# A change to a kernel

A Trainium2 kernel in raw Bass. Each change is traced through the code before it is run; then its result is given, and at the end why.

## The reference

~~~python
import math
import jax
import jax.numpy as jnp
from jax import lax
import numpy as np
D_MODEL = 2048
BATCH = 1
SEQ = 512
DEPTH = 1
CHUNK = 64
D_RNN = D_MODEL
LRU_HEADS = 8
LRU_BLOCK = D_RNN // LRU_HEADS
LRU_C = 8.0
CONV_W = 4
D_POOL = D_MODEL // 2
POOL_WINDOWS = (2, 4, 8, 16)
POOL_GROUPS = len(POOL_WINDOWS)
POOL_GW = D_POOL // POOL_GROUPS
N_BRANCH = 2
D_IN = 2 * D_RNN + D_POOL + N_BRANCH * D_MODEL
D_FF = 5632
FFN_CONV_W = 3
N_ADA = 6
EPS = 1e-6
kernel_name = "hybrid_rglru_pool_streaming_trunk"
def rms_norm(x, g):
    xf = x.astype(jnp.float32)
    y = xf * lax.rsqrt(jnp.mean(xf * xf, axis=-1, keepdims=True) + EPS)
    return (y * g.astype(jnp.float32)).astype(x.dtype)
def causal_dwconv(x, w, b):
    k_w = w.shape[0]
    s = x.shape[1]
    xp = jnp.pad(x, ((0, 0), (k_w - 1, 0), (0, 0)))
    y = b
    for k in range(k_w):
        y = y + xp[:, k:k + s] * w[k]
    return y
def _lru_combine(left, right):
    a1, b1 = left
    a2, b2 = right
    return a1 * a2, a2 * b1 + b2
def rg_lru(x, wa, ba, wx, bx, lam):
    bsz, s, _ = x.shape
    xh = x.reshape(bsz, s, LRU_HEADS, LRU_BLOCK)
    r = jax.nn.sigmoid((jnp.einsum('bshi,hij->bshj', xh, wa).reshape(bsz, s, D_RNN) + ba).astype(jnp.float32))
    i = jax.nn.sigmoid((jnp.einsum('bshi,hij->bshj', xh, wx).reshape(bsz, s, D_RNN) + bx).astype(jnp.float32))
    log_a = LRU_C * r * jax.nn.log_sigmoid(lam.astype(jnp.float32))
    a = jnp.exp(log_a)
    inp = jnp.sqrt(-jnp.expm1(2.0 * log_a)) * (i * x.astype(jnp.float32))
    _, h = lax.associative_scan(_lru_combine, (a, inp), axis=1)
    return h.astype(x.dtype)
def multiscale_pool(x, w, b, scale):
    bsz, s, _ = x.shape
    xg = x.reshape(bsz, s, POOL_GROUPS, POOL_GW).astype(jnp.float32)
    pos = jnp.arange(s, dtype=jnp.float32)
    pooled = []
    for g, win in enumerate(POOL_WINDOWS):
        xi = xg[:, :, g]
        cs0 = jnp.pad(jnp.cumsum(xi, axis=1), ((0, 0), (1, 0), (0, 0)))
        upper = cs0[:, 1:]
        lower = jnp.pad(cs0[:, :s + 1 - win], ((0, 0), (win - 1, 0), (0, 0)))
        count = jnp.minimum(pos + 1.0, float(win))[None, :, None]
        pooled.append((upper - lower) / count - xi)
    p = jnp.stack(pooled, axis=2).astype(x.dtype)
    y = jnp.einsum('bsgc,gcd->bsgd', p, w).reshape(bsz, s, D_POOL) + b
    return y * scale
def setup_inputs(seed: int = 0) -> dict:
    key = jax.random.key(seed)
    ks = jax.random.split(key, 32)
    L, D = DEPTH, D_MODEL
    f32 = jnp.float32
    def nrm(k, shape, fan_in, mult=1.0):
        return jax.random.normal(k, shape, f32) * (mult * fan_in ** -0.5)
    def small(k, shape, s=0.02):
        return jax.random.normal(k, shape, f32) * s
    u = jax.random.uniform(ks[10], (L, D_RNN), f32, 0.9, 0.999)
    sig = u ** (1.0 / LRU_C)
    lam = jnp.log(sig) - jnp.log1p(-sig)
    return {
        "x": jax.random.normal(ks[0], (BATCH, SEQ, D), f32),
        "c": jax.random.normal(ks[1], (BATCH, D), f32),
        "ada_w": nrm(ks[2], (L, D, N_ADA * D), D, 0.5),
        "ada_b": small(ks[3], (L, N_ADA * D)),
        "norm_mix_g": 1.0 + small(ks[4], (L, D)),
        "w_in": nrm(ks[5], (L, D, D_IN), D),
        "b_in": small(ks[6], (L, D_IN)),
        "conv_w": nrm(ks[7], (L, CONV_W, D_RNN), CONV_W),
        "conv_b": small(ks[8], (L, D_RNN)),
        "lru_wa": nrm(ks[9], (L, LRU_HEADS, LRU_BLOCK, LRU_BLOCK), LRU_BLOCK),
        "lru_ba": small(ks[11], (L, D_RNN)),
        "lru_wx": nrm(ks[12], (L, LRU_HEADS, LRU_BLOCK, LRU_BLOCK), LRU_BLOCK),
        "lru_bx": small(ks[13], (L, D_RNN)),
        "lru_lambda": lam,
        "pool_w": nrm(ks[14], (L, POOL_GROUPS, POOL_GW, POOL_GW), POOL_GW),
        "pool_b": small(ks[15], (L, D_POOL)),
        "pool_scale": 1.0 + small(ks[16], (L, D_POOL), 0.1),
        "proj_a": nrm(ks[17], (L, D_RNN, D), D_RNN),
        "proj_b": nrm(ks[18], (L, D_POOL, D), D_POOL),
        "w_out": nrm(ks[19], (L, D, D), D),
        "norm_ffn_g": 1.0 + small(ks[20], (L, D)),
        "w_up": nrm(ks[21], (L, D, 2 * D_FF), D),
        "ffn_conv_w": nrm(ks[22], (L, FFN_CONV_W, 2 * D_FF), FFN_CONV_W),
        "ffn_conv_b": small(ks[23], (L, 2 * D_FF)),
        "w_down": nrm(ks[24], (L, D_FF, D), D_FF),
        "final_g": 1.0 + small(ks[25], (D,)),
    }
def reference(x, c, ada_w, ada_b, norm_mix_g, w_in, b_in, conv_w, conv_b,
              lru_wa, lru_ba, lru_wx, lru_bx, lru_lambda, pool_w, pool_b,
              pool_scale, proj_a, proj_b, w_out, norm_ffn_g, w_up, ffn_conv_w,
              ffn_conv_b, w_down, final_g):
    c_act = jax.nn.silu(c)
    for l in range(DEPTH):
        mod = c_act @ ada_w[l] + ada_b[l]
        sh1, sc1, gt1, sh2, sc2, gt2 = [m[:, None, :] for m in jnp.split(mod, N_ADA, axis=-1)]
        h = rms_norm(x, norm_mix_g[l]) * (1.0 + sc1) + sh1
        z = h @ w_in[l] + b_in[l]
        x_rnn, g_rnn, x_pool, g_br = jnp.split(
            z, [D_RNN, 2 * D_RNN, 2 * D_RNN + D_POOL], axis=-1)
        xr = causal_dwconv(x_rnn, conv_w[l], conv_b[l])
        ya = rg_lru(xr, lru_wa[l], lru_ba[l], lru_wx[l], lru_bx[l], lru_lambda[l])
        ya = ya * jax.nn.gelu(g_rnn)
        yb = multiscale_pool(x_pool, pool_w[l], pool_b[l], pool_scale[l])
        gate_a, gate_b = jnp.split(jax.nn.sigmoid(g_br), N_BRANCH, axis=-1)
        merged = gate_a * (ya @ proj_a[l]) + gate_b * (yb @ proj_b[l])
        x = x + gt1 * (merged @ w_out[l])
        h = rms_norm(x, norm_ffn_g[l]) * (1.0 + sc2) + sh2
        up = causal_dwconv(h @ w_up[l], ffn_conv_w[l], ffn_conv_b[l])
        u_act, u_lin = jnp.split(up, 2, axis=-1)
        x = x + gt2 * ((jax.nn.silu(u_act) * u_lin) @ w_down[l])
    return rms_norm(x, final_g)
_drawn_inputs = setup_inputs
def setup_inputs(seed=0):
    import zlib
    import numpy as np
    out = dict(_drawn_inputs(seed))
    spreads = {}
    factors = {'norm_mix_g': 8.0,
     'b_in': 4.934,
     'conv_b': 4.944,
     'lru_wa': 2.674,
     'lru_ba': 45.294,
     'lru_bx': 21.689,
     'pool_b': 22.136,
     'pool_scale': 3.803,
     'norm_ffn_g': 8.0,
     'ffn_conv_b': 8.0,
     'final_g': 2.718}
    for name, (base, spread) in spreads.items():
        noise = np.random.default_rng([zlib.crc32(name.encode()), seed]).standard_normal(out[name].shape)
        drawn = base * np.exp(spread * noise) if base else spread * noise
        out[name] = jnp.asarray(drawn.astype(out[name].dtype))
    for name, factor in factors.items():
        out[name] = (out[name] * factor).astype(out[name].dtype)
    return out
~~~

## The kernel

This version passes the check below. Parts that the changes do not touch are left out, as marked.

~~~python
import concourse.bass as bass
from concourse import mybir
from contextlib import ExitStack
F32 = mybir.dt.float32
F32R = mybir.dt.float32r
ALU = mybir.AluOpType
ACT = mybir.ActivationFunctionType
P = 128
KB = 1024
QT = 4
UC = 256
EPS = 1e-6
LRU_C = 8.0
WINDOWS = (2, 4, 8, 16)
PAD = 16
RAW, SPLIT = 4, 2
STAGE0 = 7
CHUNK = 2
STAGE = 4
MC = 512
class Steps:
    def __init__(self, sem):
        self.sem, self.n, self.i, self.per = sem, 0, None, 0
    def done(self, instruction):
        self.n += 1
        instruction.then_inc(self.sem, 1)
    def wait(self, engine):
        engine.wait_ge(self.sem, self.n if self.i is None else self.i * self.per + self.n)
    def loop(self, i, per):
        self.i, self.per, self.first = i, per, self.n
    def end(self, turns):
        assert self.n - self.first == self.per, (self.n - self.first, self.per)
        self.n = self.first + self.per * turns
        self.i = None
def trunk_kernel(nc, x, c, ada_w, ada_b, norm_mix_g, w_in, b_in, conv_w, conv_b, lru_wa, lru_ba, lru_wx,
                 lru_bx, lru_lambda, pool_w, pool_b, pool_scale, proj_a, proj_b, w_out, norm_ffn_g, w_up,
                 ffn_conv_w, ffn_conv_b, w_down, final_g, out):
    S, D = x.shape[1], x.shape[2]
    NT = D // P
    ST = S // P
    NQ = NT // QT
    DF = w_down.shape[1]
    GROUPS = DF // P // QT
    HEADS = lru_wa.shape[1]
    TAPS = conv_w.shape[1]
    PAIRS = NT // 2
    PT = pool_b.shape[1] // P
    GT, XP, GA, GB = NT, 2 * NT, 2 * NT + PT, 3 * NT + PT
# ... lines 49 to 51 left out
    U_PW = U_GB0 + NQ
    U_GB1 = U_PW + 2
    U_B = U_GB1 + NQ
    B_SEG = 6
    B_TURNS = 3
    EARLY = 2
    R_BLOCK = EARLY + 2 * B_TURNS
    U_B2 = U_B + 2 * B_SEG * B_TURNS
    U_R = U_B2 + 4
    R_SEG = 9
    R_HEADS = 4
    R_TURNS = HEADS // R_HEADS
    U_M = U_R + R_SEG * HEADS
    U_O = U_M + 8 * PAIRS
    U_F = U_O + 4 * PAIRS
    U_L = U_F + 16
    F_SEG = 24
    U_D = U_L + F_SEG * (GROUPS - 1)
    UNITS = U_D + 8
    TWO = R_TURNS
    def rows(w):
        return w.rearrange("(t p) n -> p t n", p=P)
# ... lines 74 to 80 left out
    resid_spill = nc.dram_tensor("resid_spill", (P, NT, S), F32, kind="Internal").ap()
    pool_spill = nc.dram_tensor("pool_spill", (P, NT, S), F32, kind="Internal").ap()
    def by_tile(v):
        return v.rearrange("a (t p) -> (a t) p", p=P)
    FT = 2 * DF // P
# ... lines 86 to 91 left out
    NP = len(packs)
    place, pack_rows, param_loads = {}, [], []
    for n, pack in enumerate(packs):
        at = 0
# ... lines 96 to 103 left out
    with ctx:
        def sem(name):
            return ctx.enter_context(nc.semaphore(name))
        base = -(-nc.sbuf_base // 64) * 64
        top = [0]
        def at(name, shape, dt, offset):
            size = 4
            for n in shape[1:]:
                size *= n
            top[0] = max(top[0], offset + size)
            return nc.alloc_sbuf_tensor_at(name, shape, dt, offset=base + offset)
        TILE = 4 * S
        PAIR = 2 * TILE
        A, B, B2, C = 0, 64 * KB, 96 * KB, 128 * KB
        col_hi = at("col_hi", [P, NT, S], F32R, A)
        col_lo = at("col_lo", [P, NT, S], F32R, A + 32 * KB)
# ... lines 120 to 125 left out
        xn = at("xn", [P, NT, S], F32, B)
# ... lines 127 to 160 left out
        W = Z1 + 7 * PAIR
        UNIT = 4 * QT * UC
# ... lines 163 to 165 left out
        K = W + (RAW + 2 * SPLIT) * UNIT
        par = at("par", [P, NP * P], F32, K)
        mod = at("mod", [P, 6 * NT], F32, K + 4 * NP * P)
# ... lines 169 to 173 left out
        small = {n: at(n, [P, NT], F32, K3 + 4 * NT * k) for k, n in enumerate(names)}
# ... lines 175 to 184 left out
        ps = ctx.enter_context(nc.psum_tensor("ps", [P, 8, S], F32))
        def col(name, t, n=1):
            if isinstance(t, int):
                return par[:, place[name] + t:place[name] + t + n]
            return par[:, bass.ds(t + place[name], n)]
        def cols(tensor, t, n=1):
            return tensor[:, t:t + n] if isinstance(t, int) else tensor[:, bass.ds(t, n)]
        SH1, SC1, GT1, SH2, SC2, GT2 = (k * NT for k in range(6))
# ... lines 193 to 202 left out
        mac0, shared0, reduced0, mod0_ready = sem("mac0"), sem("shared0"), sem("reduced0"), sem("mod0_ready")
        h_ready, h_hi, h_lo = sem("h_ready"), sem("h_hi"), sem("h_lo")
# ... lines 205 to 218 left out
        sum2, var2, std2, xn2_ready, h2_ready = sem("sum2"), sem("var2"), sem("std2"), sem("xn2_ready"), sem("h2_ready")
        h2_hi, h2_lo = sem("h2_hi"), sem("h2_lo")
        tap_ready, conv_ready, silu_ready = sem("tap_ready"), sem("conv_ready"), sem("silu_ready")
        uf_ready, u_hi_ready, u_lo_ready, down_added = sem("uf_ready"), sem("u_hi_ready"), sem("u_lo_ready"), sem("down_added")
        scaled_ready, turned, rows_ready = sem("scaled_ready"), sem("turned"), sem("rows_ready")
        sum3, var3, std3, rstd3 = sem("sum3"), sem("var3"), sem("std3"), sem("rstd3")
        rows_act, rows_dve, out_stored = sem("rows_act"), sem("rows_dve"), sem("out_stored")
        steps_v = sem("steps_v")
        first_blocks = [b for q in range(NQ) for b in (SC1 // QT + q, SH1 // QT + q)]
        LATER = GT1 // QT
        CH = NT // CHUNK
        QC = 2 * CH
        SHARE = {b: () if b < 2 else ((2, 3), (3, 4, 5))[b % 2] for b in range(2 * NQ)}
        def chunk_of(n):
            return n // CH, n % CH, n % CH in SHARE[n // CH]
        def summed(n):
            ours = sum(chunk_of(m)[2] for m in range(n + 1))
            return CHUNK * (n + 1 - ours), ours
        X_BEFORE = {2: 0, 4: 1, 6: 2, 7: 3}
        UNIT_BEFORE = {11: 0, 12: 1, 18: 2, 20: 3}
        SPLIT_FIRST = 13
        H_LO_AFTER = 4
        SPLIT_AFTER = (9, 13, 17)
        split_due = {QC * (q + 1) + k: 3 * q + 2 + r for q in range(NQ - 1) for r, k in enumerate(SPLIT_AFTER)}
        h_lo_due = {QC * (q + 1) + H_LO_AFTER: q for q in range(NQ - 1)}
        B_FEED = (0, 1, 2, 3)
        R_FEED = (0, 1, 2, 4)
        R_SUM = (1, 2, 4, 5)
        EARLY_FEED = ((U_P3, U_P3 + 1, U_P3 + 3, U_GB0), (U_GB0 + 2, U_PW + 1, U_GB1, U_GB1 + 1))
        EARLY_SUM = ((U_P3 + 1, U_P3 + 2, U_GB0, U_GB0 + 1), (U_GB0 + 3, U_GB1, U_GB1 + 1, U_GB1 + 2))
        LRU_UNITS = [U_R + R_SEG * k + 6 for k in range(R_HEADS)]
        assert sorted(u % RAW for u in LRU_UNITS) == list(range(RAW))
        def lru_extra(u):
            return sum(k % RAW == u % RAW and k <= u for k in LRU_UNITS), 1
        def win_of(p):
            return (win_a, win_b)[p % 2]
        def span(start, n):
            return slice(start, start + n) if isinstance(start, int) else bass.ds(start, n)
        block = ctx.enter_context(nc.Block())
        @block.sync
        def _(sp):
            def load(u, src, i=None, n=0, dst=None):
                if i is not None:
                    sp.wait_ge(lo_made, i * n + (u - RAW + 1))
                elif u >= RAW:
                    sp.wait_ge(lo_made, u - RAW + 1)
                sp.dma_start(w_raw[:, u % RAW] if dst is None else dst, src).then_inc(w_loaded[u % RAW], 16)
            def at_reg(v):
                return v if isinstance(v, int) else sp.snap(v)
            def win(tile, q):
                return win_v[:, q * QT:(q + 1) * QT, span(at_reg(tile * P), UC)]
            def ada0(n):
                blk, k = first_blocks[n // CH], n % CH
                if n >= STAGE0:
                    rows_done, shares_done = summed(n - STAGE0)
                    if chunk_of(n - STAGE0)[2]:
                        sp.wait_ge(shared0, shares_done)
                    else:
                        sp.wait_ge(mac0, rows_done)
                sp.dma_start(ada_stage0[:, n % STAGE0], ada_v[:, k * CHUNK:(k + 1) * CHUNK, blk * MC:(blk + 1) * MC]
                             ).then_inc(ada0_in[n % STAGE0], 16)
            def p_unit(u):
                return win(XP + 2 * (u % 3), u // 3) if u < U_P3 else win(XP + 6, u - U_P3)
# ... lines 282 to 314 left out
            def proj_b_unit(j, k):
                return pb_v[:, k * QT:(k + 1) * QT, span(at_reg(j * UC), UC)]
# ... lines 317 to 339 left out
            def out_unit(k, d):
                return wout_v[:, k * QT:(k + 1) * QT, span(at_reg(d * UC), UC)]
# ... lines 342 to 353 left out
            def up(q, g, p):
                return wup_v[:, q * QT:(q + 1) * QT, span(at_reg(g * (QT * P) + ((p // 2) * UC + (p % 2) * DF)), UC)]
            def down(d, g):
                return wdn_v[:, span(at_reg(g * QT), QT), d * UC:(d + 1) * UC]
# ... lines 358 to 371 left out
        def _(pool):
            pool.memset(ones[:], 1.0).then_inc(const_ready, 1)
            pool.memset(ident[:], 0.0).then_inc(const_ready, 1)
            pool.wait_ge(const_ready, 2)
            pool.affine_select(out=ident[:], in_=ident[:], compare_op=ALU.not_equal, fill=1.0, base=0,
                               pattern=[[-1, P]], channel_multiplier=1).then_inc(const_ready, 1)
            pool.wait_ge(xT_ready, NT)
            pool.wait_ge(rstd_ready, 1)
            for t in range(NT):
                pool.tensor_tensor(xn[:, t], xT[:, t], rstd_bc[:], ALU.mult).then_inc(xn_ready, 1)
            pool.wait_ge(spilled, 32)
            pool.wait_ge(xn_ready, NT)
            pool.memset(z[:, :, 0:PAD], 0.0)
            pool.memset(count_fix[:], 1.0).then_inc(pads_ready, 1)
            pool.wait_ge(pads_ready, 1)
            for g, win_ in enumerate(WINDOWS):
                for t in range(win_ - 1):
                    last = pool.memset(count_fix[:, g, :, t:t + 1], win_ / (t + 1.0))
            last.then_inc(pads_ready, 1)
        @block.tensor
        def _(pe):
            def products(u, outs, hi, lo, ks=range(QT), start=True, stop=True, slot_of=None, last=True, i=None, n=0,
                         wait=True, tile_ready=None):
                if wait:
                    pe.wait_ge(lo_made, u + 1 if i is None else i * n + (u + 1))
                s = u % SPLIT
                order = [(m, a) for m in range(len(outs)) for a in range(len(ks))]
                if tile_ready is not None:
                    order.sort(key=lambda ma: ma[1])
                for m, a in order:
                        o, k = outs[m], ks[a]
                        if tile_ready is not None and m == 0:
                            pe.wait_ge(tile_ready, k + 1)
                        block_of = k if slot_of is None else slot_of[a]
                        wh = w_hi[:, s, block_of, m * P:(m + 1) * P]
                        wl = w_lo[:, s, block_of, m * P:(m + 1) * P]
                        pe.matmul(o, wh, hi(k), start=start and a == 0, stop=False)
                        pe.matmul(o, wh, lo(k), start=False, stop=False)
                        mm = pe.matmul(o, wl, hi(k), start=False, stop=stop and a == len(ks) - 1)
                if last:
                    mm.then_inc(unit_done, 1)
            def banks(b):
                return [ps[:, b], ps[:, b + 1]]
            def tiles(hi, lo, q):
                return (lambda k: hi[:, q * QT + k]), (lambda k: lo[:, q * QT + k])
            def over_model(u, b, hi, lo, i=None, n=0, nq=NQ, qs=None):
                for q in range(nq) if qs is None else qs:
                    products(u + q, banks(b), *tiles(hi, lo, q), start=q == 0, stop=q == nq - 1, i=i, n=n)
            def turn_packs(ns):
                for n in ns:
                    r = pack_rows[n]
                    mm = pe.transpose(ps[:, 4 + n // 4, (n % 4) * P:(n % 4) * P + r], pack_in[0:r, n], ident[0:r, 0:r])
                mm.then_inc(par_turned, 1)
# ... lines 425 to 439 left out
            def spread(bank):
                for s in range(ST):
                    mm = pe.matmul(ps[:, bank, s * P:(s + 1) * P], rstd_wide[:, s], ident[:], start=True, stop=True)
                mm.then_inc(rstd_spread, 1)
            def position_sums(pairs, bank, sem_):
                pe.wait_ge(sq_used, pairs)
                for s in range(ST):
                    mm = pe.matmul(ps[:, bank, s:s + 1], sq_sum[:, s * P:(s + 1) * P], ones[:, 0:1], start=True, stop=True)
                mm.then_inc(sem_, 1)
            def share0(b):
                for k in SHARE[b]:
                    n = b * CH + k
                    pe.wait_ge(ada0_in[n % STAGE0], 16 * (n // STAGE0 + 1))
                    if k == SHARE[b][0]:
                        pe.wait_ge(mod0_ready, b - 1)
                    for r in range(CHUNK):
                        t = k * CHUNK + r
                        for m in range(QT):
                            mm = pe.matmul(ps[:, 6 + b % 2, b * QT + m:b * QT + m + 1],
                                           ada_stage0[:, n % STAGE0, r, m * P:(m + 1) * P], small["cact"][:, t:t + 1],
                                           start=k == SHARE[b][0] and r == 0 and m == 0, stop=False)
                    mm.then_inc(shared0, 1)
            def reduce0(b):
                pe.wait_ge(mac0, summed(CH * (b + 1) - 1)[0])
                for m in range(QT):
                    mm = pe.matmul(ps[:, 6 + b % 2, b * QT + m:b * QT + m + 1], ada_acc0[:, b % 2, m * P:(m + 1) * P],
                                   ones[:, 0:1], start=not SHARE[b] and m == 0, stop=m == QT - 1)
                mm.then_inc(reduced0, 1)
            def reduce(seg, bank, i=None, segs=0):
                pe.wait_ge(mac, NT * (seg + 1) if i is None else i * (segs * NT) + NT * (seg + 1))
                for m in range(QT):
                    mm = pe.matmul(ps[:, bank, m:m + 1], ada_acc[:, m * P:(m + 1) * P], ones[:, 0:1], start=True, stop=True)
                mm.then_inc(reduced, 1)
            pe.wait_ge(rstd_cast, 1)
            pe.wait_ge(par_ready, 2)
            spread(4)
            reduce0(0)
            reduce0(1)
            for q in range(NQ):
                if q < NQ - 1:
                    share0(2 * q + 2)
                pe.wait_ge(h_lo, q + 1)
                for p in range(3):
                    products(3 * q + p, banks(2 * p), *tiles(col_hi, col_lo, q), start=q == 0, stop=q == NQ - 1)
                    if q < NQ - 1 and p != 1:
                        reduce0(2 * q + 2 + p // 2)
                    if q < NQ - 1 and p == 1:
                        share0(2 * q + 3)
            pe.wait_ge(mod0_ready, 2 * NQ)
            over_model(U_P3, 6, col_hi, col_lo)
            over_model(U_GB0, 0, col_hi, col_lo, qs=(0, 1, 2))
            pe.wait_ge(z_ready, len(WINDOWS))
            reduce(0, 7)
            over_model(U_GB0, 0, col_hi, col_lo, qs=(3,))
            pe.wait_ge(pool_lo_ready, len(WINDOWS))
            for g, b in enumerate((2, 4, 6, 0)):
                if g == 3:
                    pe.wait_ge(gate_ready, 1)
                products(U_PW + g // 2, banks(b), (lambda k, g=g: pool_hi[:, 2 * g + k]),
                         (lambda k, g=g: pool_lo[:, 2 * g + k]), ks=range(2), slot_of=[2 * (g % 2), 2 * (g % 2) + 1],
                         last=g % 2 == 1, wait=g % 2 == 0)
            pe.wait_ge(yb_f, 1)
            over_model(U_GB1, 2, col_hi, col_lo)
# ... lines 503 to 512 left out
            with pe.Fori(0, R_TURNS) as i:
                n = R_SEG * R_HEADS
                for head in range(R_HEADS):
# ... lines 516 to 521 left out
                    for gate in range(2):
                        products(u + 6, banks(4 + 2 * gate), lambda k: xr_hi[:, k], lambda k: xr_lo[:, k], ks=range(2),
                                 slot_of=[2 * gate, 2 * gate + 1], last=gate == 1, wait=gate == 0, i=i, n=n)
                    over_model(u + 5, 2, col_hi, col_lo, i, n, qs=(2, 3))
            pe.wait_ge(gates_ready, HEADS)
# ... lines 527 to 548 left out
            def down(u, d, i=None):
                if d >= 2:
                    base_ = 0 if i is not None else 8 * (GROUPS - 1)
                    pe.wait_ge(down_added, base_ + d - 1 if i is None else i * 8 + (d - 1))
                products(u + d, banks(4 + 2 * (d % 2)), lambda k: u_hi[:, k], lambda k: u_lo[:, k], i=i, n=F_SEG)
# ... lines 554 to 561 left out
            def turn(d):
                pe.wait_ge(scaled_ready, d + 1)
                if d >= 2:
                    pe.wait_ge(rows_ready, d - 1)
                for s in range(ST):
                    for m in range(2):
                        o = ps[:, 2 * (d % 2) + s // 2, (s % 2) * UC + m * P:(s % 2) * UC + (m + 1) * P]
                        mm = pe.transpose(o, scaled[:, d % 2, m, s * P:(s + 1) * P], ident[:])
                mm.then_inc(turned, 1)
# ... lines 571 to 582 left out
        def _(act):
            def split(u, i=None, n=0, extra=0, extra_n=0):
                need = 16 * (u // RAW + 1 + extra)
                act.wait_ge(w_loaded[u % RAW], need if i is None else i * (16 * (n // RAW + extra_n)) + need)
                if u >= SPLIT:
                    act.wait_ge(unit_done, u - 1 if i is None else i * n + (u - 1))
                act.activation(w_hi[:, u % SPLIT], w_raw[:, u % RAW], ACT.Copy).then_inc(hi_made, 1)
            def split_range(us, extra=0):
                for u in us:
                    split(u, extra=extra)
            def feed(seg, quarter, i=None, segs=0):
                for t in range(STAGE * quarter, STAGE * (quarter + 1)):
                    start = (LATER + seg) * MC if i is None else act.snap(i * (segs * MC) + (LATER + seg) * MC)
                    if seg or quarter:
                        done = NT * seg + t - STAGE + 1
                        act.wait_ge(mac, done if i is None else i * (segs * NT) + done)
                    act.dma_start(ada_stage[:, t % STAGE], ada_v[:, t, span(start, MC)]).then_inc(ada_in[t % STAGE], 16)
            def biased(outs, b, func, name, tile, sem_, count=2):
                for m in range(count):
                    a_ = act.activation(outs[m], ps[:, b + m], func, bias=col(name, tile + m), scale=1.0)
                a_.then_inc(sem_, 1)
            for n, a, count, v in param_loads:
                if n:
                    act.dma_start(pack_in[a:a + count, n], v).then_inc(params_in, 16)
            act.wait_ge(par_ready, 1)
            act.activation(small["cact"][:], col("c", 0, NT), ACT.Sigmoid).then_inc(sig_c, 1)
            for s in range(ST):
                act.wait_ge(x_in[s], 16)
                if s:
                    act.wait_ge(sq_rows, s)
                act.activation(square_out[:], x_rows[:, s], ACT.Square, accum_out=row_sq[:, s:s + 1]).then_inc(sq_rows, 1)
                for q in range(NQ):
                    act.wait_ge(x_turned, NQ * s + q + 1)
                    act.activation(xT[:, QT * q:QT * (q + 1), s * P:(s + 1) * P],
                                   ps[:, q].rearrange("p (t c) -> p t c", t=QT), ACT.Copy).then_inc(xT_ready, 1)
            act.wait_ge(rstd_rows, 1)
            act.activation(row_rstd[:], row_rstd[:], ACT.Sqrt).then_inc(std_rows, 1)
            split(0)
            split(1)
            def h_quarter(q):
                act.wait_ge(mod0_ready, 2 * (q + 1))
                act.wait_ge(xn_ready, QT * (q + 1))
                for t in range(QT * q, QT * (q + 1)):
                    a_ = act.activation(xn[:, t], xn[:, t], ACT.Identity, bias=mod[:, SH1 + t:SH1 + t + 1],
                                        scale=small["gain1"][:, t:t + 1])
                a_.then_inc(h_ready, 1)
                act.wait_ge(h_ready, q + 1)
                act.activation(col_hi[:, QT * q:QT * (q + 1)], xn[:, QT * q:QT * (q + 1)], ACT.Copy).then_inc(h_hi, 1)
            for q in range(NQ):
                h_quarter(q)
                if q < NQ - 1:
                    split_range(range(3 * q + 2, 3 * q + 5))
            def pool_in(p, b):
                if p == 0:
                    act.wait_ge(pads_ready, 2)
                else:
                    act.wait_ge(pool_f, p)
                biased([z[:, m, PAD:] for m in range(2)], b, ACT.Identity, "b_in", XP + 2 * p, z_ready)
                act.wait_ge(pool_f, p + 1)
                act.activation(pool_hi[:, 2 * p:2 * p + 2], win_of(p)[:, :, PAD:], ACT.Copy).then_inc(pool_hi_ready, 1)
            for p in range(3):
                split(9 + p + 2)
                pool_in(p, 2 * p)
            def position(u, extra=0):
                split(u + 2)
                for seg in range(EARLY):
                    if u in EARLY_FEED[seg]:
                        feed(seg, EARLY_FEED[seg].index(u))
# ... lines 651 to 655 left out
            act.wait_ge(rate_in, 1)
            act.activation(small["sig_l"][:], small["lam_abs"][:], ACT.Sigmoid, scale=-1.0).then_inc(lam_sig, 1)
            biased([gate_b[:, 0, m] for m in range(2)], 0, ACT.Sigmoid, "b_in", GB, gate_ready)
            for k in range(2):
                position(U_PW + k)
                for g in (2 * k, 2 * k + 1):
                    act.wait_ge(yb_f, g + 1)
                    act.activation(yb_hi[:, 2 * g:2 * g + 2], ybf[:], ACT.Copy).then_inc(yb_hi_ready, 1)
            for u in range(U_GB1, U_B):
                position(u)
            biased([gate_b[:, 1, m] for m in range(2)], 2, ACT.Sigmoid, "b_in", GB + 2, gate_ready)
            def store_pb(j, i=None):
                start = 2 * j if i is None else act.snap(i * 4 + 2 * j)
                act.wait_ge(pb_made, j + 1 if i is None else i * 2 + (j + 1))
                act.dma_start(pool_spill[:, span(start, 2)], pbf[:]).then_inc(spilled, 16)
# ... lines 671 to 685 left out
            with act.Fori(0, R_TURNS) as i:
                n = R_SEG * R_HEADS
                for head in range(R_HEADS):
                    seg, tile = R_BLOCK + head, i * (2 * R_HEADS) + 2 * head
                    nth = i * R_HEADS + (head + 1)
                    for k in range(R_SEG):
# ... lines 692 to 695 left out
                        if k == 3:
                            biased([z[:, m, PAD:] for m in range(2)], 0, ACT.Identity, "b_in", tile, z_ready)
                            act.wait_ge(xr_ready, nth)
                            act.activation(xr_hi[:], xr[:], ACT.Copy).then_inc(xr_hi_ready, 1)
                        if k == 6:
                            biased([decay[:, m] for m in range(2)], 4, ACT.Sigmoid, "ba", tile, r_ready)
                            biased([inp[:, m] for m in range(2)], 6, ACT.Sigmoid, "bx", tile, gates_ready)
                            act.wait_ge(gates_ready, nth)
                            for m in range(2):
                                a_ = act.activation(tanh_q[:, m], decay[:, m], ACT.Tanh, scale=cols(small["rate"], tile + m))
                            a_.then_inc(tanh_ready, 1)
                        if k == 7:
                            act.wait_ge(tanh_ready, nth)
                            for m in range(2):
                                a_ = act.activation(decay[:, m], decay[:, m], ACT.Exp, scale=cols(small["neg_rate"], tile + m))
                            a_.then_inc(decay_ready, 1)
                            act.wait_ge(decay_ready, nth)
                            act.activation(z[:, :, PAD:], decay[:], ACT.Square).then_inc(decay_sq, 1)
                        if k == 8:
# ... lines 715 to 717 left out
                            act.wait_ge(ya_f, nth)
                            act.activation(br_hi[:, bass.ds(act.snap(tile), 2)], gelu[:], ACT.Copy).then_inc(ya_hi_ready, 1)
            with act.Fori(0, PAIRS) as i:
                for k in range(8):
# ... lines 722 to 726 left out
            def merge_hi(d):
                act.wait_ge(merged_ready, d + 1)
                act.activation(col_hi[:, 2 * d:2 * d + 2], merged[:, 2 * d:2 * d + 2], ACT.Copy).then_inc(mg_hi, 1)
            def squares(d, i=None, count=None):
                start = 2 * d if i is None else act.snap(i * 4 + 2 * d)
                act.wait_ge(x2_ready, d + 1 if i is None else i * 2 + (d + 1))
                act.activation(sq[:], resid[:, span(start, 2)], ACT.Square).then_inc(sq_ready, 1)
# ... lines 734 to 750 left out
            def h2_tile(t):
                act.wait_ge(xn2_ready, t + 1)
                act.activation(h2f[:, t % QT], h2f[:, t % QT], ACT.Identity, bias=mod[:, SH2 + t:SH2 + t + 1],
                               scale=small["gain2"][:, t:t + 1]).then_inc(h2_ready, 1)
                act.wait_ge(h2_ready, t + 1)
                act.activation(col_hi[:, t], h2f[:, t % QT], ACT.Copy).then_inc(h2_hi, 1)
            def conv_post(pair, b, nth, i, g4):
                buf = conv_l if pair % 2 else conv_a
                if pair >= 2:
                    act.wait_ge(u_lo_ready if pair % 2 else silu_ready, 1 if i is None else i * 2 + 3)
                for m in range(2):
                    tile = (2 * (pair // 2) + m + (pair % 2) * (DF // P)) + g4
                    a_ = act.activation(buf[:, m], ps[:, b + m], ACT.Identity, bias=col("ffn_b", tile), scale=col("ffn_w2", tile))
                a_.then_inc(tap_ready, 1)
                act.wait_ge(conv_ready, nth)
                if pair % 2 == 0:
                    act.activation(silu_a[:, pair // 2], conv_a[:], ACT.Silu).then_inc(silu_ready, 1)
            def u_high(pair, nth):
                act.wait_ge(uf_ready, nth)
                k = pair // 2
                act.activation(u_hi[:, 2 * k:2 * k + 2], conv_l[:], ACT.Copy).then_inc(u_hi_ready, 1)
            for t in range(QT):
                h2_tile(t)
# ... lines 774 to 790 left out
            def copy_rows(d):
                act.wait_ge(turned, d + 1)
                src = ps[:, 2 * (d % 2):2 * (d % 2) + 2].rearrange("p b (s c) -> p (b s) c", s=2)
                act.activation(rows_out[:, :, d * UC:(d + 1) * UC], src, ACT.Copy).then_inc(rows_ready, 1)
            for d in range(8):
                if U_D + d + 2 < UNITS:
# ... lines 797 to 801 left out
                for m in range(2):
                    t = 2 * d + m
                    a_ = act.activation(scaled[:, d % 2, m], resid[:, t], ACT.Copy, scale=col("g_out", t))
                a_.then_inc(scaled_ready, 1)
                if d >= 2:
                    copy_rows(d - 2)
# ... lines 808 to 812 left out
            for s in range(1, ST, 2):
                act.activation(rows_out[:, s], rows_out[:, s], ACT.Copy, scale=row_rstd[:, s:s + 1]).then_inc(rows_act, 1)
        @block.vector
        def _(v):
            own = Steps(steps_v)
            def split(u, i=None, n=0):
                v.wait_ge(hi_made, u + 1 if i is None else i * n + (u + 1))
                v.tensor_tensor(w_lo[:, u % SPLIT], w_raw[:, u % RAW], w_hi[:, u % SPLIT].bitcast(F32), ALU.subtract
                                ).then_inc(lo_made, 1)
            def low(out_, full, high, sem_):
                v.tensor_tensor(out_, full, high.bitcast(F32), ALU.subtract).then_inc(sem_, 1)
            def take_packs(ns, turn):
                v.wait_ge(par_turned, turn)
                for n in ns:
                    last = v.tensor_copy(par[:, n * P:n * P + pack_rows[n]], ps[:, 4 + n // 4, (n % 4) * P:(n % 4) * P + pack_rows[n]])
                last.then_inc(par_ready, 1)
            take_packs(range(1), 1)
            v.wait_ge(par_ready, 1)
            v.wait_ge(sig_c, 1)
            v.wait_ge(const_ready, 3)
            cact = small["cact"]
            v.tensor_tensor(cact[:], cact[:], col("c", 0, NT), ALU.mult).then_inc(cact_ready, 1)
            v.wait_ge(cact_ready, 1)
            def mac_chunk0(n):
                b, k, shared = chunk_of(n)
                if shared:
                    return
                acc = ada_acc0[:, b % 2]
                so_far = summed(n)[0] - CHUNK
                v.wait_ge(ada0_in[n % STAGE0], 16 * (n // STAGE0 + 1))
                if k == 0 and b >= 2:
                    v.wait_ge(reduced0, b - 1)
                for r in range(CHUNK):
                    t = k * CHUNK + r
                    w = ada_stage0[:, n % STAGE0, r]
                    if t == 0:
                        v.tensor_scalar(acc, w, cact[:, 0:1], None, ALU.mult).then_inc(mac0, 1)
                    else:
                        v.wait_ge(mac0, so_far + r)
                        v.scalar_tensor_tensor(acc, w, cact[:, t:t + 1], acc, ALU.mult, ALU.add).then_inc(mac0, 1)
            def mod0(b):
                v.wait_ge(reduced0, b + 1)
                t = first_blocks[b] * QT
                if b % 2 == 0:
                    own.done(v.tensor_tensor(mod[:, t:t + QT], ps[:, 6 + b % 2, b * QT:(b + 1) * QT], col("ada_b", t, QT), ALU.add))
                    own.wait(v)
                    k = t - SC1
                    v.scalar_tensor_tensor(small["gain1"][:, k:k + QT], mod[:, t:t + QT], 1.0, col("g_mix", k, QT),
                                           ALU.add, ALU.mult).then_inc(mod0_ready, 1)
                else:
                    v.tensor_tensor(mod[:, t:t + QT], ps[:, 6 + b % 2, b * QT:(b + 1) * QT], col("ada_b", t, QT), ALU.add
                                    ).then_inc(mod0_ready, 1)
            def widen_rstd():
                own.done(v.reciprocal(row_rstd[:], row_rstd[:]))
                own.wait(v)
                for s in range(ST):
                    last = v.tensor_scalar(rstd_wide[:, s], ones[:], row_rstd[:, s:s + 1], None, ALU.mult)
                last.then_inc(rstd_cast, 1)
            def h_low(q):
                v.wait_ge(h_hi, q + 1)
                low(col_lo[:, QT * q:QT * (q + 1)], xn[:, QT * q:QT * (q + 1)], col_hi[:, QT * q:QT * (q + 1)], h_lo)
            for n in range(QC * NQ):
                mac_chunk0(n)
                if n == 5:
                    take_packs(range(1, NP), 2)
                if n == 8:
                    v.wait_ge(sq_rows, ST)
                    v.tensor_scalar(row_rstd[:], row_sq[:], 1.0 / D, EPS, ALU.mult, ALU.add).then_inc(rstd_rows, 1)
                if n == 10:
                    v.wait_ge(std_rows, 1)
                    widen_rstd()
                if n == 12:
                    v.wait_ge(rstd_spread, 1)
                    v.tensor_copy(rstd_bc[:], ps[:, 4]).then_inc(rstd_ready, 1)
                if n == SPLIT_FIRST:
                    split(0)
                    split(1)
                if n % CH == 2 and n > CH:
                    mod0(n // CH - 1)
                if n in h_lo_due:
                    h_low(h_lo_due[n])
                if n in split_due:
                    split(split_due[n])
            mod0(2 * NQ - 1)
            for n in sorted(split_due):
                if n >= QC * NQ:
                    split(split_due[n])
            h_low(NQ - 1)
            def pool_windows(p):
                v.wait_ge(z_ready, p + 1)
# ... lines 903 to 905 left out
                for r in range(p + 1):
                    dst = bufs[r % 2]
                    lo_ = 2 * step - 1
                    own.done(v.tensor_tensor(dst[:, :, lo_:], src[:, :, lo_:], src[:, :, lo_ - step:PAD + S - step], ALU.add))
                    own.wait(v)
                    src, step = dst, 2 * step
                own.done(v.tensor_tensor(src[:, :, PAD:2 * PAD], src[:, :, PAD:2 * PAD], count_fix[:, p], ALU.mult))
                own.wait(v)
                assert src is win_of(p)
                v.scalar_tensor_tensor(src[:, :, PAD:], src[:, :, PAD:], 1.0 / WINDOWS[p], z[:, :, PAD:], ALU.mult,
# ... lines 916 to 918 left out
            def macs(seg, quarter, i=None, segs=0):
                for t in range(STAGE * quarter, STAGE * (quarter + 1)):
                    need = 16 * (NT // STAGE * seg + quarter + 1)
                    v.wait_ge(ada_in[t % STAGE], need if i is None else i * (16 * (NT // STAGE) * segs) + need)
                    w = ada_stage[:, t % STAGE]
                    if t == 0:
                        v.tensor_scalar(ada_acc[:], w, cact[:, 0:1], None, ALU.mult).then_inc(mac, 1)
                    else:
                        so_far = NT * seg + t
                        v.wait_ge(mac, so_far if i is None else i * (segs * NT) + so_far)
                        v.scalar_tensor_tensor(ada_acc[:], w, cact[:, t:t + 1], ada_acc[:], ALU.mult, ALU.add
                                               ).then_inc(mac, 1)
            def modulation(seg, bank, i=None, segs=0):
                t = (LATER + seg) * QT if i is None else v.snap(i * (segs * QT) + (LATER + seg) * QT)
                tb = (LATER + seg) * QT if i is None else i * (segs * QT) + (LATER + seg) * QT
                v.wait_ge(reduced, seg + 1 if i is None else i * segs + (seg + 1))
                v.tensor_tensor(mod[:, span(t, QT)], ps[:, bank, 0:QT], col("ada_b", tb, QT), ALU.add).then_inc(mod_ready, 1)
            def position(u):
                split(u + 2)
                for seg in range(EARLY):
                    if u in EARLY_SUM[seg]:
                        macs(seg, EARLY_SUM[seg].index(u))
                if u == U_GB0 + 2:
                    modulation(0, 7)
# ... lines 943 to 949 left out
            def step_(ins):
                own.done(ins)
                own.wait(v)
            step_(v.tensor_scalar(sm["lam_neg"][:], col("lam", 0, NT), -1.0, None, ALU.mult))
            v.tensor_tensor(sm["lam_abs"][:], sm["lam_neg"][:], col("lam", 0, NT), ALU.max).then_inc(rate_in, 1)
# ... lines 955 to 982 left out
            def share_b(j, i=None, b=4):
                v.wait_ge(gate_ready, j + 1 if i is None else i * 2 + (j + 1))
                v.wait_ge(spilled, 16 * (j + 2) if i is None else i * 32 + 16 * (j + 2))
                v.tensor_tensor(pbf[:], ps[:, b:b + 2], gate_b[:, j % 2], ALU.mult).then_inc(pb_made, 1)
# ... lines 987 to 1061 left out
            def merge_lo(d):
                v.wait_ge(mg_hi, d + 1)
                low(col_lo[:, 2 * d:2 * d + 2], merged[:, 2 * d:2 * d + 2], col_hi[:, 2 * d:2 * d + 2], mg_lo)
            def add_squares(count):
                v.wait_ge(sq_ready, count)
                if not isinstance(count, int) or count > 1:
                    v.wait_ge(sq_used, count - 1)
                step_(v.tensor_tensor(sq_sum[:], sq_sum[:], sq[:, 0], ALU.add))
                v.tensor_tensor(sq_sum[:], sq_sum[:], sq[:, 1], ALU.add).then_inc(sq_used, 1)
            def add_out(d, b, i=None):
                tile = 2 * d if i is None else i * 4 + 2 * d
                for m in range(2):
                    r = resid[:, 2 * d + m] if i is None else resid[:, bass.ds(v.snap(tile + m), 1)].rearrange("p a s -> p (a s)")
                    last = v.scalar_tensor_tensor(r, ps[:, b + m], cols(mod, tile + (GT1 + m)), r, ALU.mult, ALU.add)
                last.then_inc(x2_ready, 1)
                add_squares(d + 1 if i is None else i * 2 + (d + 1))
# ... lines 1078 to 1106 left out
            def xn2(t):
                if t >= QT:
                    v.wait_ge(h2_lo, t - QT + 1)
                v.tensor_tensor(h2f[:, t % QT], resid[:, t], rstd_bc[:], ALU.mult).then_inc(xn2_ready, 1)
            def h2_low(t):
                v.wait_ge(h2_hi, t + 1)
                low(col_lo[:, t], h2f[:, t % QT], col_hi[:, t], h2_lo)
            def conv_taps(pair, b, nth, g4):
                buf = conv_l if pair % 2 else conv_a
                v.wait_ge(tap_ready, nth)
                for tap in (1, 2):
                    for m in range(2):
                        tile = (2 * (pair // 2) + m + (pair % 2) * (DF // P)) + g4
                        last = v.scalar_tensor_tensor(buf[:, m, tap:], ps[:, b + m, 0:S - tap],
                                                      col("ffn_w1" if tap == 1 else "ffn_w0", tile), buf[:, m, tap:],
                                                      ALU.mult, ALU.add)
                    if tap == 1:
                        step_(last)
                last.then_inc(conv_ready, 1)
            def make_u(pair, nth_conv, nth_silu, nth):
                k = pair // 2
                v.wait_ge(conv_ready, nth_conv)
                v.wait_ge(silu_ready, nth_silu)
                v.tensor_tensor(conv_l[:], silu_a[:, k], conv_l[:], ALU.mult).then_inc(uf_ready, 1)
                v.wait_ge(u_hi_ready, nth)
                low(u_lo[:, 2 * k:2 * k + 2], conv_l[:], u_hi[:, 2 * k:2 * k + 2], u_lo_ready)
            def add_down(d, b=None):
                b = 4 + 2 * (d % 2) if b is None else b
                for m in range(2):
                    t = 2 * d + m
                    last = v.scalar_tensor_tensor(resid[:, t], ps[:, b + m], mod[:, GT2 + t:GT2 + t + 1],
                                                  resid[:, t], ALU.mult, ALU.add)
                last.then_inc(down_added, 1)
# ... lines 1140 to 1180 left out
_INS = ['x', 'c', 'ada_w', 'ada_b', 'norm_mix_g', 'w_in', 'b_in', 'conv_w', 'conv_b', 'lru_wa', 'lru_ba', 'lru_wx',
        'lru_bx', 'lru_lambda', 'pool_w', 'pool_b', 'pool_scale', 'proj_a', 'proj_b', 'w_out', 'norm_ffn_g', 'w_up',
        'ffn_conv_w', 'ffn_conv_b', 'w_down', 'final_g']
_OUTS = [((1, 512, 2048), 'float32')]
def kernel(**inputs):
# ... lines 1186 to 1191 left out
    for name in _INS:
        a = _np.ascontiguousarray(inputs[name])
        arrays[f"in_{name}_dram"] = a
        args.append(nc.dram_tensor(f"in_{name}_dram", a.shape, _mybir.dt.from_np(a.dtype), kind="ExternalInput").ap())
    for i, (shape, dtype) in enumerate(_OUTS):
        dt = _mybir.dt.from_np(_np.dtype(dtype))
        args.append(nc.dram_tensor(f"out_{i}_dram", shape, dt, kind="ExternalOutput").ap())
# ... lines 1199 to 1203 left out
~~~

## The check

Each version is built for the chip and then run in the instruction-level simulator with its race detector on. The run must end, and the outputs must be finite and agree with the reference within bounds. A version can fail by a data race, a semaphore race, a deadlock, NaN or inf, wrong values, a read of memory that it has not written, or a refusal by the build. The simulator fills memory that was never written with NaN and refuses most reads of bytes that still belong to an earlier tile.

## Change 1, to the kernel above

~~~diff
--- before.py
+++ after.py
@@ -228,19 +228,18 @@
         LATER = GT1 // QT
         CH = NT // CHUNK
         QC = 2 * CH
-        SHARE = {b: () if b < 2 else ((2, 3), (3, 4, 5))[b % 2] for b in range(2 * NQ)}
+        SHARE = {b: () if b < 2 else ((0, 1, 2, 3), ())[b % 2] for b in range(2 * NQ)}
         def chunk_of(n):
             return n // CH, n % CH, n % CH in SHARE[n // CH]
         def summed(n):
             ours = sum(chunk_of(m)[2] for m in range(n + 1))
             return CHUNK * (n + 1 - ours), ours
-        X_BEFORE = {2: 0, 4: 1, 6: 2, 7: 3}
+        X_BEFORE = {1: 0, 2: 1, 3: 2, 4: 3}
         UNIT_BEFORE = {11: 0, 12: 1, 18: 2, 20: 3}
         SPLIT_FIRST = 13
-        H_LO_AFTER = 4
         SPLIT_AFTER = (9, 13, 17)
         split_due = {QC * (q + 1) + k: 3 * q + 2 + r for q in range(NQ - 1) for r, k in enumerate(SPLIT_AFTER)}
-        h_lo_due = {QC * (q + 1) + H_LO_AFTER: q for q in range(NQ - 1)}
+        h_lo_due = {QC * (q + 1) + 1: q for q in range(NQ - 1)}
         B_FEED = (0, 1, 2, 3)
         R_FEED = (0, 1, 2, 4)
         R_SUM = (1, 2, 4, 5)
@@ -391,7 +390,7 @@
         @block.tensor
         def _(pe):
             def products(u, outs, hi, lo, ks=range(QT), start=True, stop=True, slot_of=None, last=True, i=None, n=0,
-                         wait=True, tile_ready=None):
+                         wait=True, tile_ready=None, tile0=0):
                 if wait:
                     pe.wait_ge(lo_made, u + 1 if i is None else i * n + (u + 1))
                 s = u % SPLIT
@@ -401,7 +400,7 @@
                 for m, a in order:
                         o, k = outs[m], ks[a]
                         if tile_ready is not None and m == 0:
-                            pe.wait_ge(tile_ready, k + 1)
+                            pe.wait_ge(tile_ready, tile0 + k + 1)
                         block_of = k if slot_of is None else slot_of[a]
                         wh = w_hi[:, s, block_of, m * P:(m + 1) * P]
                         wl = w_lo[:, s, block_of, m * P:(m + 1) * P]
@@ -478,9 +477,9 @@
             for q in range(NQ):
                 if q < NQ - 1:
                     share0(2 * q + 2)
-                pe.wait_ge(h_lo, q + 1)
                 for p in range(3):
-                    products(3 * q + p, banks(2 * p), *tiles(col_hi, col_lo, q), start=q == 0, stop=q == NQ - 1)
+                    products(3 * q + p, banks(2 * p), *tiles(col_hi, col_lo, q), start=q == 0, stop=q == NQ - 1,
+                             tile_ready=h_lo if p == 0 else None, tile0=QT * q)
                     if q < NQ - 1 and p != 1:
                         reduce0(2 * q + 2 + p // 2)
                     if q < NQ - 1 and p == 1:
@@ -622,12 +621,15 @@
             def h_quarter(q):
                 act.wait_ge(mod0_ready, 2 * (q + 1))
                 act.wait_ge(xn_ready, QT * (q + 1))
+                def high(t):
+                    act.wait_ge(h_ready, t + 1)
+                    act.activation(col_hi[:, t], xn[:, t], ACT.Copy).then_inc(h_hi, 1)
                 for t in range(QT * q, QT * (q + 1)):
-                    a_ = act.activation(xn[:, t], xn[:, t], ACT.Identity, bias=mod[:, SH1 + t:SH1 + t + 1],
-                                        scale=small["gain1"][:, t:t + 1])
-                a_.then_inc(h_ready, 1)
-                act.wait_ge(h_ready, q + 1)
-                act.activation(col_hi[:, QT * q:QT * (q + 1)], xn[:, QT * q:QT * (q + 1)], ACT.Copy).then_inc(h_hi, 1)
+                    act.activation(xn[:, t], xn[:, t], ACT.Identity, bias=mod[:, SH1 + t:SH1 + t + 1],
+                                   scale=small["gain1"][:, t:t + 1]).then_inc(h_ready, 1)
+                    if t > QT * q:
+                        high(t - 1)
+                high(QT * (q + 1) - 1)
             for q in range(NQ):
                 h_quarter(q)
                 if q < NQ - 1:
@@ -840,13 +842,14 @@
                 acc = ada_acc0[:, b % 2]
                 so_far = summed(n)[0] - CHUNK
                 v.wait_ge(ada0_in[n % STAGE0], 16 * (n // STAGE0 + 1))
-                if k == 0 and b >= 2:
+                first = min(set(range(CH)) - set(SHARE[b]))
+                if k == first and b >= 2:
                     v.wait_ge(reduced0, b - 1)
                 for r in range(CHUNK):
                     t = k * CHUNK + r
                     w = ada_stage0[:, n % STAGE0, r]
-                    if t == 0:
-                        v.tensor_scalar(acc, w, cact[:, 0:1], None, ALU.mult).then_inc(mac0, 1)
+                    if k == first and r == 0:
+                        v.tensor_scalar(acc, w, cact[:, t:t + 1], None, ALU.mult).then_inc(mac0, 1)
                     else:
                         v.wait_ge(mac0, so_far + r)
                         v.scalar_tensor_tensor(acc, w, cact[:, t:t + 1], acc, ALU.mult, ALU.add).then_inc(mac0, 1)
@@ -869,25 +872,28 @@
                     last = v.tensor_scalar(rstd_wide[:, s], ones[:], row_rstd[:, s:s + 1], None, ALU.mult)
                 last.then_inc(rstd_cast, 1)
             def h_low(q):
-                v.wait_ge(h_hi, q + 1)
-                low(col_lo[:, QT * q:QT * (q + 1)], xn[:, QT * q:QT * (q + 1)], col_hi[:, QT * q:QT * (q + 1)], h_lo)
+                for t in range(QT * q, QT * (q + 1)):
+                    v.wait_ge(h_hi, t + 1)
+                    low(col_lo[:, t], xn[:, t], col_hi[:, t], h_lo)
             for n in range(QC * NQ):
                 mac_chunk0(n)
+                if n == 4:
+                    take_packs(range(1, NP), 2)
                 if n == 5:
-                    take_packs(range(1, NP), 2)
-                if n == 8:
                     v.wait_ge(sq_rows, ST)
                     v.tensor_scalar(row_rstd[:], row_sq[:], 1.0 / D, EPS, ALU.mult, ALU.add).then_inc(rstd_rows, 1)
-                if n == 10:
+                if n == 6:
                     v.wait_ge(std_rows, 1)
                     widen_rstd()
-                if n == 12:
+                if n == 8:
                     v.wait_ge(rstd_spread, 1)
                     v.tensor_copy(rstd_bc[:], ps[:, 4]).then_inc(rstd_ready, 1)
                 if n == SPLIT_FIRST:
                     split(0)
                     split(1)
-                if n % CH == 2 and n > CH:
+                if n % CH == 2 and n > CH and n // CH % 2:
+                    mod0(n // CH - 1)
+                if n % QC == 0 and n:
                     mod0(n // CH - 1)
                 if n in h_lo_due:
                     h_low(h_lo_due[n])
~~~

### Trace

1. The hunks in order.
- `SHARE`: even blocks from 2 give chunks 0 to 3 to PE, odd blocks give none. It touches `shared0`, `mac0`, `ada_stage0`, `ada_acc0` and PSUM banks 6 and 7.
- `X_BEFORE`: x loads are queued before ada chunks 1 to 4. `H_LO_AFTER` goes, and `h_lo_due` becomes 17, 33, 49.
- `products`: gains `tile0`; the first unit of each quarter waits on `h_lo` per tile instead of once per quarter.
- `h_quarter`: `h_ready` and `h_hi` count tiles (16) instead of quarters (4).
- `mac_chunk0`: the accumulator starts at the first unshared chunk.
- `h_low`: one instruction and one `h_lo` increment per tile.
- DVE loop: packs at n=4, row statistics at 5, widening at 6, `rstd_bc` at 8, `mod0` at new places.

2. Sizes: NT=16, QT=NQ=4, CH=8, QC=16, so n runs 0 to 63. Shared chunks are 16..19, 32..35 and 48..51. `share0` of an odd block loops over nothing; `mm.then_inc` sits inside the `for k` loop, so an empty block uses no undefined name.

3. Is the accumulator begun properly? At n=20, b=2, `first = min({4..7}) = 4`, so `tensor_scalar(acc, w, cact[:, 8:9])` overwrites slot 0 after `reduced0 >= 1`, which is block 0's reduction. `summed(20)` is 2*(21-4)=34, `so_far`=32; r=0 makes 33 and r=1 waits 33. At n=21 the wait is 34. At n=24 (b=3) `first`=0 and the wait is `reduced0 >= 2`. At n=36 the wait is `reduced0 >= 3`, at n=52 it is 5, at n=56 it is 6. Each names the reduction that last read that slot. The stale accumulator is never added in, so the sum is whole: rows 0..7 by PE and 8..15 by DVE.

4. Does the PSUM sum stay whole? For b=2 `share0` has `start` only on k=0, r=0, m=0. The PSUM page says a start clears the bits of the whole bank on the written quadrants and that a later matmul overwrites where bits are clear and adds where set. Columns m=1..3 therefore overwrite first, then add; `reduce0(2)` has `start=not SHARE[b] and m == 0` = False and adds. For b=3 `start` is True at m=0, and columns 12..15 get the whole DVE sum. Earlier columns keep data and are not accumulated again. This closes.

5. Bank collisions. Even blocks: `share0(b)` waits `mod0_ready >= b - 1`, so `mod0(b-2)` has finished reading bank 6. Odd blocks lost that wait along with their share. Can `reduce0(3)` write bank 7 while `mod0(1)` reads it? On PE, `reduce0(3)` follows `products(0)`, whose first wait is `h_lo >= 1`; that comes after `h_hi`, and `h_quarter(0)` waits `mod0_ready >= 2`, after `mod0(1)`. `reduce0(5)` follows waits up to `h_lo >= 8`, behind `mod0_ready >= 4`; `reduce0(7)` follows 12, behind 6. The new order is transitive through ACT and DVE but real. The later use of banks 6 and 7 by `U_P3` waits `mod0_ready >= 2 * NQ`.

6. Order of `mod0`: n=10 gives 0; 16 gives 1; 26 gives 2; 32 gives 3; 42 gives 4; 48 gives 5; 58 gives 6; then 7 after the loop. At n=18 `n // CH % 2` is 0, so nothing is doubled. `mod0_ready` therefore still counts in block order.

7. Start-up waits. At n=4 `take_packs` needs `par_turned` 2, at n=5 `sq_rows` 4, at n=6 `std_rows`. SP issues chunks 0 to 6 with no slot wait, and the x loads now precede chunk 4, so x does not depend on DVE advancing. The printed ACT x loop waits on `x_in`, `sq_rows`, `x_turned` and `par_ready >= 1` only. PE's x turning is left out and not guessed at. At n=8 `rstd_spread` needs `rstd_cast` (n=6) and `par_ready` 2 (n=4), both issued. `ps[:, 4]` is written by `spread(4)` only after `par_ready` 2, so the packs have been read out. The params `mod0(0)` reads at n=10 were copied before the loop, by `take_packs(range(1), 1)`.

8. Deadlock in the first trip. At n=16, `mod0(1)` needs `reduce0(1)`, which needs `mac0 >= 32`, complete at n=15. At n=17 `h_low(0)` needs `h_hi` 1..4: ACT needs `mod0_ready` 2 and `xn_ready` 4; Pool has `rstd_ready`. PE is not needed. `share0(2)` needs chunks 16..19, whose slots wait on chunks 9..12, done. At n=20 the chunk's slot waits on 13, done; chunk 23 waits `shared0 >= 1`, from PE. At n=25 `split(2)` needs ACT's split, needing `unit_done >= 1`; `products(0)` has `lo_made` 1 from n=13 and `h_lo` 4 from n=17. At n=26 `reduce0(2)` needs `mac0 >= 40`, complete at n=23. At n=29 ACT's `split(3)` needs `unit_done >= 2`: `products(1)` has `lo_made` 2.

9. Middle trip. At n=32 `mod0(3)` needs `reduce0(3)`, behind `products(2)` (`lo_made` 3, from n=25) and `mac0 >= 56`, complete at n=31. At n=33 `h_low(1)` now precedes `split(4)` on DVE. Does ACT need DVE's `split(4)` first? ACT does `split(4)` then `h_quarter(1)`; that split needs `unit_done >= 3` and the load of unit 4, which waits `lo_made >= 1`. No cycle. `share0(4)` needs `mod0_ready` 3 (n=26) and slots freed by 25..28. `products(3)` needs `lo_made` 4 (n=29) and `h_lo` 5..8. SP's placing of units from 4 on is left out; by the chunk slots alone, at n=33 SP can go on to chunk 42, since 32..35 are consumed by PE without DVE.

10. Last trip. At n=49 `h_low(2)` needs ACT `split(7)`, which needs `unit_done >= 6`; `products(5)` has `lo_made` 6 from n=41. After the loop `mod0(7)` needs `reduce0(7)` behind `products(8)` (`lo_made` 9, n=57). `split(10)` follows `products(8)`; `h_low(3)` then gives 13..16, and `products(9)` waits `tile0=12` plus 1..4.

11. Per-tile handshake. `high(t)` waits `h_ready >= t+1` after the in-place Identity; `low` waits `h_hi >= t+1`. The sort orders pairs by a with m=0 before m=1, so each tile is waited for before its first use; starts remain at a==0 in each bank. Units p=1 and 2 follow on the same PE queue. `col_hi[:, t]` bitcast is the same shape as in `h2_low`. The printed lines have no remaining wait on the old quarter counts; unseen lines are not judged.

12. Stage slots: for a shared n-7 SP waits `shared0`, counted by `summed`; for n=23 it is 1, for n=26 it is 4, for n=39 it is 5. PE increments in that order.

13. No fault was found. The riskiest access is `reduce0(3)` into bank 7 with its share wait gone; it closes by `act.wait_ge(mod0_ready, 2 * (q + 1))` ahead of `h_lo`. The forecast is a pass, with left-out SP and PE placement as the remaining doubt.

Verdict before the run: it passes the check (chance of passing: 88 in 100).

### Result

The version passed the check.

## Why change 1 passed

A near version gave wrong values:

~~~text
output 0 (1, 512, 2048): relative error 6.812e-01 (under 2e-2 is asked for); farthest at (0, 417, 1596): -4.349864482879639 for -24.467273712158203
~~~

From that version to this one:

~~~diff
--- before.py
+++ after.py
@@ -843,11 +843,12 @@
                 so_far = summed(n)[0] - CHUNK
                 v.wait_ge(ada0_in[n % STAGE0], 16 * (n // STAGE0 + 1))
-                if k == 0 and b >= 2:
+                first = min(set(range(CH)) - set(SHARE[b]))
+                if k == first and b >= 2:
                     v.wait_ge(reduced0, b - 1)
                 for r in range(CHUNK):
                     t = k * CHUNK + r
                     w = ada_stage0[:, n % STAGE0, r]
-                    if t == 0:
-                        v.tensor_scalar(acc, w, cact[:, 0:1], None, ALU.mult).then_inc(mac0, 1)
+                    if k == first and r == 0:
+                        v.tensor_scalar(acc, w, cact[:, t:t + 1], None, ALU.mult).then_inc(mac0, 1)
                     else:
                         v.wait_ge(mac0, so_far + r)
~~~

The place most easily broken is the start of `ada_acc0` for even blocks from 2. The new `SHARE` gives chunks 0 to 3 to PE, and `mac_chunk0` returns at `if shared:`. With the old tests `k == 0` and `t == 0`, no unshared chunk of blocks 2, 4 and 6 would meet them. Slot 0 would never restart: block 2 would add rows 8 to 15 onto block 0's finished sum, and blocks 4 and 6 onto all of that. `reduce0` and then `mod0` would carry the excess into `mod` and `gain1` for quarters 1 to 3.

The near version differs only in these lines and came out finite but wrong, relative error 6.812e-01. The excess in `gain1` is the likely route; the message names only an output element. Its lost wait on `reduced0` made no race there, because `mod0(b - 2)` waits for that reduction earlier on the same DVE queue.

In the passing version `first` is 4 for those blocks, so `k == first and r == 0` overwrites the slot using `cact[:, t:t + 1]` with t=8. Before the change, from block 2 on, odd blocks shared (3, 4, 5) and even ones (2, 3), so chunk 0 always stayed on DVE.

The deciding rule comes from the code: the first term DVE itself adds must overwrite.

The trace in hindsight. Step 3 decided it: it ran n=20 with `first` = 4, `so_far` 32, and found that the old sum is not added in, which is what the near version got wrong. One detail of step 5 is false: the first wait of `products(0)` is `lo_made >= 1`, and `h_lo >= 1` comes after it; the order that step needs still holds, since `reduce0(3)` follows both waits on the PE queue. Step 13 names `reduce0(3)` into bank 7 as riskiest; that order does hold through `mod0_ready`, but the near failure lay in step 3's lines. Step 7 rests on left-out lines for PE's x turning and for how SP uses `X_BEFORE`, and step 9 for SP's placing of units. The pass settles those doubts for the simulator; no run on a chip is shown.

To carry over. When a change moves part of an accumulation to another engine, check that the first term left on the old engine still overwrites the accumulator and still waits for its last reader, for every block's share.
